# A change to a kernel

A Trainium2 kernel in raw Bass. Each change is traced through the code before it is run; then its result is given, and at the end why.

## The inputs

From the reference program:

~~~python
D_MODEL = 1024
BATCH = 1
SEQ = 256
DEPTH = 1
D_RNN = 1024
RNN_BLOCKS = 16
RNN_BLOCK = D_RNN // RNN_BLOCKS
CONV_W = 4
RGLRU_C = 8.0
N_HEADS = 8
HEAD_DIM = 64
V_DIM = 2 * HEAD_DIM
ATT_QK = N_HEADS * 2 * HEAD_DIM
ATT_V = N_HEADS * V_DIM
Q_BLOCK = 128
N_BRANCH = 2
D_IN = 2 * D_RNN + 2 * ATT_QK + ATT_V + N_BRANCH * D_MODEL
NUM_BUCKETS = 32
MAX_EXACT = NUM_BUCKETS // 2
MAX_DISTANCE = 128
N_EXPERTS = 32
TOP_K = 4
D_FF = D_MODEL
SWIGLU_LIMIT = 7.0
SWIGLU_ALPHA = 1.702
MOE_BLOCK = 128
EPS = 1e-6
NEG_INF = -1e30
kernel_name = 'hybrid_rglru_diffattn_moe_block'
_drawn_inputs = setup_inputs
def setup_inputs(seed: int = 0) -> dict:
    key = jax.random.key(seed)
    ks = jax.random.split(key, 32)
    L = DEPTH
    def nrm(k, shape, scale):
        return jax.random.normal(k, shape, jnp.float32) * scale
    a0 = jax.random.uniform(ks[9], (L, D_RNN), jnp.float32, 0.9, 0.999)
    return {
        'x': nrm(ks[0], (BATCH, SEQ, D_MODEL), 1.0),
        'norm_mix_g': 1.0 + nrm(ks[1], (L, D_MODEL), 0.05),
        'w_in': nrm(ks[2], (L, D_MODEL, D_IN), D_MODEL ** -0.5),
        'conv_w': nrm(ks[3], (L, CONV_W, D_RNN), CONV_W ** -0.5),
        'conv_b': nrm(ks[4], (L, D_RNN), 0.02),
        'w_rg_a': nrm(ks[5], (L, RNN_BLOCKS, RNN_BLOCK, RNN_BLOCK), RNN_BLOCK ** -0.5),
        'b_rg_a': nrm(ks[6], (L, RNN_BLOCKS, RNN_BLOCK), 0.02),
        'w_rg_x': nrm(ks[7], (L, RNN_BLOCKS, RNN_BLOCK, RNN_BLOCK), RNN_BLOCK ** -0.5),
        'b_rg_x': nrm(ks[8], (L, RNN_BLOCKS, RNN_BLOCK), 0.02),
        'lru_lambda': jnp.log(a0) - jnp.log1p(-a0),
        'diff_lambda_q1': nrm(ks[10], (L, HEAD_DIM), 0.1),
        'diff_lambda_k1': nrm(ks[11], (L, HEAD_DIM), 0.1),
        'diff_lambda_q2': nrm(ks[12], (L, HEAD_DIM), 0.1),
        'diff_lambda_k2': nrm(ks[13], (L, HEAD_DIM), 0.1),
        'subln_g': 1.0 + nrm(ks[14], (L, V_DIM), 0.05),
        'rel_bias_table': nrm(ks[15], (NUM_BUCKETS, N_HEADS), 0.3),
        'w_proj_rnn': nrm(ks[16], (L, D_RNN, D_MODEL), D_RNN ** -0.5),
        'w_proj_att': nrm(ks[17], (L, ATT_V, D_MODEL), ATT_V ** -0.5),
        'w_out': nrm(ks[18], (L, D_MODEL, D_MODEL), D_MODEL ** -0.5),
        'norm_ffn_g': 1.0 + nrm(ks[19], (L, D_MODEL), 0.05),
        'w_router': nrm(ks[20], (L, D_MODEL, N_EXPERTS), D_MODEL ** -0.5),
        'b_router': nrm(ks[21], (L, N_EXPERTS), 0.01),
        'w_gate_e': nrm(ks[22], (L, N_EXPERTS, D_MODEL, D_FF), D_MODEL ** -0.5),
        'b_gate_e': nrm(ks[23], (L, N_EXPERTS, D_FF), 0.02),
        'w_up_e': nrm(ks[24], (L, N_EXPERTS, D_MODEL, D_FF), D_MODEL ** -0.5),
        'b_up_e': nrm(ks[25], (L, N_EXPERTS, D_FF), 0.02),
        'w_down_e': nrm(ks[26], (L, N_EXPERTS, D_FF, D_MODEL), D_FF ** -0.5),
        'b_down_e': nrm(ks[27], (L, N_EXPERTS, D_MODEL), 0.02),
        'norm_final_g': 1.0 + nrm(ks[28], (D_MODEL,), 0.05),
    }
def setup_inputs(seed=0):
    import zlib
    import numpy as np
    out = dict(_drawn_inputs(seed))
    spreads = {}
    factors = {'b_rg_a': 20.541,
     'b_rg_x': 14.037,
     'diff_lambda_q1': 4.374,
     'b_gate_e': 6.717,
     'b_up_e': 8.0,
     'b_down_e': 6.354,
     'b_router': 2.73}
    for name, (base, spread) in spreads.items():
        noise = np.random.default_rng([zlib.crc32(name.encode()), seed]).standard_normal(out[name].shape)
        drawn = base * np.exp(spread * noise) if base else spread * noise
        out[name] = __import__('jax').numpy.asarray(drawn.astype(out[name].dtype))
    for name, factor in factors.items():
        out[name] = (out[name] * factor).astype(out[name].dtype)
    return out
~~~

## The kernel

This version passes the check below. Parts that the changes do not touch are left out, as marked.

~~~python
import math
from contextlib import ExitStack
import numpy as np
import concourse.bass as bass
from concourse import mybir
F32 = mybir.dt.float32
BF16 = mybir.dt.bfloat16
I32 = mybir.dt.int32
ALU = mybir.AluOpType
ACT = mybir.ActivationFunctionType
AX_X = mybir.AxisListType.X
P = 128
D = 1024
KC = D // P
T = 256
TT = T // P
H = 8
HD = 64
VD = 128
RB = 64
NBUCKET = 32
NE = 32
TOPK = 4
JB = 64
JOBS = 48
# ... lines 26 to 28 left out
RING = 5
HALVES = 2
WARM = 11
CH = 512
HALF = CH // 2
NQ = 2
HEAD_ROWS = 32
GATE_BANKS = [0, 2, 3, 4, 5, 6, 7, 1]
KQ = KC // NQ
# ... lines 38 to 46 left out
V_CONVW, V_CONVB, V_BA, V_BX, V_LAM, V_SUB, V_FFN = 0, 32, 40, 48, 56, 64, 65
NV = 73
COLUMN = {"xr": 0, "gr": D, "q": 2 * D, "k": 3 * D, "v": 4 * D, "g0": 5 * D, "g1": 6 * D}
BLOCKED = ["k", "gr", "g0", "g1", "prnn", "patt"]
STREAM = [(m, c) for m in ["xr", "v", "q"] for c in range(D // CH)]
# ... lines 52 to 57 stand in the diff
UNITS += [(m, 0, n) for m in BLOCKED for n in range(7)]
# ... lines 59 to 69 stand in the diff
    return unit(BLOCKED[j], n) + 1
def block_out(j, n):
    return unit("k") + (2 * j + n if j < 4 else 4 + j + n)
# ... lines 73 to 110 left out
def hybrid_block(nc, A, out):
    with ExitStack() as ctx:
# ... lines 113 to 117 left out
        WU = sb("w_up_sb", [P, KC, D])
        WD = sb("w_down_sb", [P, KC, D])
        wst = WD[:, :, :].rearrange("p a n -> p (a n)").rearrange("p (s k n) -> p s k n", s=2, k=KC)
        arena = sb("arena", [P, 12, 2048])
# ... lines 122 to 129 left out
        iT = tile(5)
# ... lines 131 to 141 left out
        x2 = tile(8, TT)
# ... lines 143 to 149 left out
        xT = tile(4)
# ... lines 151 to 162 left out
        r_log, r_gt, r_eq, r_rank, r_exp = (rt(64 * n, TT, NE) for n in range(5))
# ... lines 164 to 171 left out
        ident = sb("ident", [P, P])
        ones = sb("ones", [P, T])
# ... lines 174 to 179 left out
        pvT = sb("pvT", [P, NV])
        sp = sb("sp", [P, 8, KC])
        wr = sb("wr", [P, KC, NE])
# ... lines 183 to 202 left out
        ohj = sp[:, :, :].rearrange("p a n -> p (a n)")[:, 0:JOBS]
        ohb = [pvT[:, b * JB // 2:(b + 1) * JB // 2].bitcast(BF16) for b in range(2)]
        edge = [ctx.enter_context(nc.psum_tensor(f"bank{i}", [P, 512], F32)) for i in (0, 1)]
        both = [ctx.enter_context(nc.psum_tensor(f"banks{i}", [P, 2, 512], F32)) for i in (2, 4)]
        last = [ctx.enter_context(nc.psum_tensor(f"bank{i}", [P, 512], F32)) for i in (6, 7)]
        bank = edge + [two[:, n, :] for two in both for n in range(2)] + last
        def halves(ps):
            return ps[:, :].rearrange("p (a b) -> p a b", a=2)
        def quarters(ps):
            return ps[:, :].rearrange("p (a b) -> p a b", a=4)
# ... lines 213 to 217 left out
        turned_bank = [bank[6], bank[6], bank[7], bank[7], bank[6]]
        low_banks = [bank[2], bank[6]]
        value_low = WU[:, KQ:KC, :].rearrange("p a n -> p (a n)").rearrange("p (k n) -> p k n", k=KC)
        value_high = WG[:, KQ:KC, :].rearrange("p a n -> p (a n)").rearrange("p (k n) -> p k n", k=KC)
        token_sums = [WU[:, 0:2, :].rearrange("p a n -> p (a n)")[:, n * CH:(n + 1) * CH].rearrange("p (k t) -> p k t", k=KQ)
                      for n in range(4)]
# ... lines 224 to 232 stand in the diff
        blocks_at = [(WQ[0], WQ[1], WQ[2], DQ[0]), (WQ[0], WQ[3], DQ[3], DQ[2]),
                     (WQ[0], DQ[1], WQ[1], DQ[0]), (WQ[0], WQ[3], DQ[2], UQ),
                     (DQ[0], DQ[1], DQ[3], DQ[2]), (DQ[0], VQ, EQ, DQ[3])]
        sums_at = [(WQ[1], EQ, UQ, DQ[1]), (WQ[3], WQ[2], EQ, UQ), (DQ[1], DQ[3], WQ[2], EQ), (WQ[3], WQ[1], DQ[3], WQ[2]),
                   (DQ[1], EQ, UQ, OQ), (VQ, DQ[1], UQ, OQ)]
        block_tile = [kT, xrT, iT, rT, xcT, xcT]
# ... lines 239 to 244 stand in the diff
        query_quarters = [qT[:, n * KQ:(n + 1) * KQ, ::-1][:, :, t * P:(t + 1) * P] for t in range(TT) for n in range(2)]
# ... lines 246 to 256 left out
        half_loaded = [[sem(f"ring_{n}_loaded_{q}") for q in range(NQ)] for n in range(RING)]
        quarter_loaded = [[sem(f"{name}_quarter_{q}_loaded") for q in range(NQ)] for name in ("first_down", "next_up")]
        last_down_loaded = [[sem(f"last_down_{b}_loaded_{q}") for q in range(NQ)] for b in range(2)]
        dve_order = sem("dve_order")
        x_loaded = [s["x_0_then_block_11_loaded"], s["x_1_then_block_12_loaded"]]
        xr_loaded = [s["first_then_block_22_loaded"], chunk_loaded[0], chunk_loaded[1], s["fourth_then_early_quarter_loaded"]]
        out_loaded = [s["query_b12_then_out_0_loaded"], s["query_b22_then_out_1_loaded"]]
# ... lines 264 to 280 left out
        def _(eng):
            eng.dma_start(hn[:, 0, :], A["x"][0, 0:P, :]).then_inc(x_loaded[0], 16)
            eng.dma_start(gain[:, :], A["norm_mix_g"].rearrange("l (c p) -> (l c) p", p=P)).then_inc(s["gain_then_block_21_loaded"], 16)
            for b in (0, 2, 1, 3):
                rows, col = b // 2 * CH, COLUMN["xr"] + b % 2 * CH
                src = A["w_in"][0][rows:rows + CH, col:col + CH].rearrange("(k p) n -> p k n", p=P)
# ... lines 287 to 292 left out
            def chunk(i):
                m, c = STREAM[i]
                w, col = A["w_in"][0], COLUMN[m] + c * CH
                src = w[:, col:col + CH].rearrange("(k p) n -> p k n", p=P)
                place = value_low if m == "v" else wst[:, c]
# ... lines 298 to 318 left out
            for g, name in enumerate(["w_rg_a", "w_rg_x"]):
                for half in range(2):
                    src = A[name][0].rearrange("(n b) c d -> b c n d", b=2)[half]
                    rows = half ^ g
                    eng.dma_start(gate_blocks[rows * RB:(rows + 1) * RB, g * KC:(g + 1) * KC, :],
                                  src).then_inc(s["gate_inputs_loaded"], 16)
            eng.dma_start(wr[:, :, :], A["w_router"][0].rearrange("(k p) e -> p k e", p=P)
                          ).then_inc(s["low_half_then_late_tables_loaded"], 16)
            eng.dma_start(brb[:, :], broadcast(A["b_router"], NE)).then_inc(s["low_half_then_late_tables_loaded"], 16)
            eng.dma_start(g2T[:, :], A["norm_ffn_g"].rearrange("l (p c) -> (l p) c", c=KC)
                          ).then_inc(s["low_half_then_late_tables_loaded"], 16)
# ... lines 330 to 334 left out
            def whole_load(m, slot, expert):
                src = A[m][0][expert, :, :].rearrange("a (p k) n -> p (a k) n", p=P)
                eng.dma_start(ring[slot][:, :, :], src).then_inc(half_loaded[slot][0], 16)
                eng.sem_inc(half_loaded[slot][1], 16)
            def expert_load(m, slot, q, expert):
                if m == "w_down_e":
                    rows = D // NQ
                    src = A[m][0][expert, q * rows:(q + 1) * rows, :].rearrange("a (p k) n -> p (a k) n", p=P)
                else:
                    src = A[m][0][expert, :, :].rearrange("a (p k) n -> p (a k) n", p=P)[:, q * KQ:(q + 1) * KQ, :]
                eng.dma_start(ring[slot][:, q * KQ:(q + 1) * KQ, :], src).then_inc(half_loaded[slot][q], 16)
            def quarter_load(m, slot, first, expert, done):
                if m == "w_down_e":
                    q = first // KQ
                    src = A[m][0][expert, q * CH:(q + 1) * CH, :].rearrange("a (p k) n -> p (a k) n", p=P)
                    src = src[:, first % KQ:first % KQ + 2, :]
# ... lines 351 to 359 stand in the diff
                                  xcT[half * RB:(half + 1) * RB, first:last, :]).then_inc(swapped, 16)
# ... lines 361 to 363 left out
            for b, place in ((1, query_12), (3, query_22)):
                rows, col = b // 2 * CH, COLUMN["q"] + CH
                eng.dma_start(place, A["w_in"][0][rows:rows + CH, col:col + CH].rearrange("(k p) n -> p k n", p=P)
                              ).then_inc(out_loaded[b // 2], 16)
            eng.wait_ge(s["conv_ready"], 2)
            swap_halves(4, 8, s["gate_inputs_loaded"])
            def steps(m, slot, first, last, expert, done):
                if m == "w_down_e":
                    q = first // KQ
                    src = A[m][0][expert, q * CH:(q + 1) * CH, :].rearrange("(p k) n -> p k n", p=P)
                    src = src[:, first % KQ:last - q * KQ, :]
                else:
                    src = A[m][0][expert, :, :].rearrange("(p k) n -> p k n", p=P)[:, first:last, :]
                eng.dma_start(ring[slot][:, first:last, :], src).then_inc(done, 16)
            def apart(x, m, expert, done):
                k, place = step_apart[x]
                src = A[m][0][expert, :, :].rearrange("(p k) n -> p k n", p=P)
                eng.dma_start(place, src[:, k, :]).then_inc(done, 16)
            def block_load(j, b):
                m = BLOCKED[j]
                w = A[{"prnn": "w_proj_rnn", "patt": "w_proj_att"}[m] if j >= 4 else "w_in"][0]
                rows, col = b // 2 * CH, (COLUMN[m] if j < 4 else 0) + b % 2 * CH
# ... lines 386 to 401 left out
            for copy in range(3):
                rows = slice(copy * NE, (copy + 1) * NE)
# ... lines 404 to 408 left out
            eng.wait_ge(s["unit_done"], block_done(0, 0))
            eng.wait_ge(s["sums_ready"], block_sums(0, 3))
            block_load(1, 0)
            eng.wait_ge(s["unit_done"], block_done(0, 4))
            block_load(2, 2)
            eng.wait_ge(s["unit_done"], block_done(0, 5))
            block_load(2, 1)
            eng.wait_ge(s["unit_done"], block_done(0, 6))
            block_load(2, 3)
            eng.wait_ge(s["unit_done"], block_done(1, 0))
            eng.wait_ge(s["sums_ready"], block_sums(1, 3))
            block_load(2, 0)
            eng.wait_ge(s["unit_done"], block_done(1, 4))
            block_load(3, 1)
            eng.wait_ge(s["unit_done"], block_done(1, 5))
            block_load(3, 3)
            eng.wait_ge(s["unit_done"], block_done(1, 6))
            block_load(3, 2)
            eng.wait_ge(s["unit_done"], block_done(2, 0))
            eng.wait_ge(s["sums_ready"], block_sums(2, 3))
            block_load(3, 0)
            eng.wait_ge(s["unit_done"], block_done(2, 6))
            block_load(4, 0)
            block_load(4, 1)
# ... lines 433 to 440 stand in the diff
            block_load(4, 2)
            eng.wait_ge(s["unit_done"], block_done(3, 5))
            steps("w_gate_e", 0, KQ, KC - 1, 0, half_loaded[0][1])
            steps("w_down_e", 0, KC - 1, KC, 0, s["steps_ahead_loaded"])
            eng.wait_ge(s["head_done"], H)
            block_load(5, 1)
            eng.wait_ge(s["unit_done"], block_done(4, 0))
            eng.wait_ge(s["sums_ready"], block_sums(4, 3))
            block_load(5, 0)
            eng.wait_ge(s["unit_done"], block_done(4, 1))
            eng.wait_ge(s["sums_ready"], block_sums(4, 4))
# ... lines 452 to 465 stand in the diff
            eng.wait_ge(s["unit_done"], block_done(5, 6))
            steps("w_up_e", 3, 1, KQ, 1, half_loaded[3][0])
# ... lines 468 to 488 stand in the diff
                return bass.ds(e, 1)
            MATRICES = ["w_gate_e", "w_up_e", "w_gate_e", "w_up_e", "w_down_e", "w_down_e"]
# ... lines 491 to 537 left out
            for q in range(NQ):
                place_free(more, AHEAD, 4, q)
                rows = A["w_down_e"][0][first, q * CH:(q + 1) * CH, :].rearrange("a (p k) n -> p (a k) n", p=P)
# ... lines 541 to 544 left out
            for h in range(2):
                for q in range(NQ):
                    rows = A["w_down_e"][0][second, q * CH:(q + 1) * CH, h * CH:(h + 1) * CH].rearrange("a (p k) n -> p (a k) n", p=P)
# ... lines 548 to 584 left out
            eng.memset(ohj, 0.0).then_inc(s["job_tiles_cleared"], 1)
            eng.wait_ge(s["job_tiles_cleared"], 1)
# ... lines 587 to 614 left out
        def _(eng):
# ... lines 616 to 712 left out
            for step in range(11):
# ... lines 714 to 724 left out
                if step == 4:
                    eng.wait_ge(s["unit_out"], block_out(1, 2))
                    eng.wait_ge(s["parts_ready"], block_parts(1, 5))
                    eng.activation(xcT[:, :, :], xrT[:, :, :], ACT.Square).then_inc(s["gelu_square"], 1)
                if step == 8:
                    eng.wait_ge(s["gelu_in"], 1)
                    eng.activation(xcT[:, :, :], xcT[:, :, :], ACT.Tanh, scale=GELU_B).then_inc(s["tanh_ready"], 1)
                if step == 9:
                    block_tanh(2)
            eng.wait_ge(s["head_out"], H)
# ... lines 735 to 747 left out
                eng.activation(small[:, t, 3:4], small[:, t, 2:3], ACT.Sqrt).then_inc(s[f"{name}_std"], 1)
            def exps_of_logits(t):
# ... lines 750 to 755 stand in the diff
                eng.wait_ge(s["mixed"], n + 1)
# ... lines 757 to 763 stand in the diff
                eng.activation(by_step(x2p[:, t, :])[:, :, lo // KC:(lo + wide) // KC],
                               columns_of(part), ACT.Copy).then_inc(s["residual_copied"], 1)
            eng.activation(st[:, 0, 0:1], ones[:, 0:1], ACT.Exp)
# ... lines 767 to 771 left out
            eng.activation(table[0:2 * NE], bank[3][0:2 * NE, 0:T], ACT.Copy).then_inc(s["table_out"], 1)
            eng.wait_ge(s["job_table_ready"], 1)
            turns = eng.value_load(jobi[0:1, JOBS:JOBS + 1], min_val=7, max_val=11)
            def one_pair(it, i, another=True):
                def sigmoid(b):
# ... lines 777 to 779 left out
                    eng.activation(sg, gm, ACT.Sigmoid, scale=SWIGLU_ALPHA).then_inc(job["sigmoid"], 1)
                def activation_out(b):
                    eng.wait_ge(job["activation_turned"], it * (2 * BODY) + (2 * i + b + 2))
                    eng.activation(avT[b], quarters(bank[0 if b else 3]), ACT.Copy).then_inc(job["activation_out"], 1)
# ... lines 784 to 832 left out
        def _(eng):
            count = [0]
            def link(ins):
                count[0] += 1
                ins.then_inc(dve_order, 1)
                eng.wait_ge(dve_order, count[0])
# ... lines 839 to 865 left out
            eng.tensor_tensor(token_sums[0], second[:, 0:KQ], second[:, KQ:KC], ALU.add).then_inc(s["token_then_query_sums_ready"], 1)
# ... lines 867 to 869 left out
            eng.tensor_tensor(token_sums[1], token_sums[0], first[:, 0:KQ], ALU.subtract).then_inc(s["token_then_query_sums_ready"], 1)
# ... lines 871 to 875 left out
            eng.tensor_tensor(token_sums[2], first[:, 0:KQ], second[:, 0:KQ], ALU.subtract).then_inc(s["token_then_query_sums_ready"], 1)
# ... lines 877 to 879 left out
            eng.tensor_tensor(token_sums[3], first[:, KQ:KC], token_sums[1], ALU.subtract).then_inc(s["token_then_query_sums_ready"], 1)
# ... lines 881 to 951 left out
            eng.tensor_tensor(query_one, query_12, query_11, ALU.subtract).then_inc(s["token_then_query_sums_ready"], 1)
# ... lines 953 to 974 left out
            eng.tensor_tensor(query_two, query_22, query_one, ALU.subtract).then_inc(s["token_then_query_sums_ready"], 1)
            eng.wait_ge(s["token_then_query_sums_ready"], 6)
            eng.tensor_tensor(query_three, query_two, query_11, ALU.subtract).then_inc(s["token_then_query_sums_ready"], 1)
            eng.wait_ge(s["unit_done"], q_done(2))
            eng.tensor_tensor(query_four, query_21, query_two, ALU.subtract).then_inc(s["token_then_query_sums_ready"], 1)
# ... lines 980 to 1023 left out
            def block_part(j, n):
                if n == 0 or n == 2 and j < 4:
                    return
                _, q12, q21, q22 = block_quarters[j]
                done = {1: 0, 2: 1, 3: 1, 4: 2, 5: 3, 6: 4}[n]
                eng.wait_ge(s["unit_done"], block_done(j, n))
                if n == 1:
                    eng.wait_ge(s["unit_out"], block_out(j, 1))
                    if j > 0:
                        eng.wait_ge(s["scan_ready"], 1)
                    if j == 5:
                        eng.wait_ge(s["prnn_gated"], 4)
                else:
                    eng.wait_ge(s["parts_ready"], block_parts(j, done))
                ps = quarters(block_bank(j, n))
                if n == 2:
                    gated(j, 0, ps)
                    return
                out, part = {1: (q12, q21), 3: (q22, q12), 4: (q22, q22), 5: (q21, q12), 6: (q12, q12)}[n]
                eng.tensor_tensor(out, part, ps, ALU.add).then_inc(s["parts_ready"], 1)
                if j >= 4 and n > 3:
                    eng.wait_ge(s["parts_ready"], block_parts(j, n - 1))
                    quarter = {4: 3, 5: 2, 6: 1}[n]
                    gated(j, quarter, block_quarters[j][quarter])
            def gated(j, quarter, part):
# ... lines 1049 to 1055 left out
                merged = block_quarters[2][quarter]
                eng.tensor_tensor(merged, merged, g, ALU.add).then_inc(s["merged"], 1)
# ... lines 1058 to 1074 left out
            eng.wait_ge(s["unit_out"], unit("q") + 1)
# ... lines 1076 to 1091 left out
            eng.wait_ge(s["multiplier_ready"], 1)
            link(eng.tensor_tensor(iT[:, :, :], iT[:, :, :], rT[:, :, :], ALU.mult))
# ... lines 1094 to 1107 stand in the diff
                s1 = sc[:, b, 0:512].rearrange("p (n k) -> p n k", n=2)
                s0 = sc[:, b, 512:768].rearrange("p (n k) -> p n k", n=2)
# ... lines 1110 to 1115 left out
                eng.tensor_scalar(st[:, b, 0:4], st[:, b, 8:12], -1.0, None, ALU.mult
                                  ).then_inc(s["scores_ready"], 1)
# ... lines 1118 to 1183 left out
            token_sum(5, 2)
            block_part(4, 6)
# ... lines 1186 to 1215 stand in the diff
                blocks = slice(lo // P, (lo + wide) // P)
                eng.wait_ge(s["ffn_turned"], n + 1)
                eng.tensor_copy(xT[:, blocks, t * P:(t + 1) * P], quarters(turned_bank[n])[:, 0:wide // P]
                                ).then_inc(s["ffn_high_out"], 1)
            def top(t):
# ... lines 1221 to 1227 stand in the diff
                fourth = r_max[:, t, TOPK - 1:TOPK]
                link(eng.tensor_scalar(r_gt[:, t, :], r_log[:, t, :], fourth, None, ALU.is_gt))
                eng.tensor_scalar(r_eq[:, t, :], r_log[:, t, :], fourth, None, ALU.is_equal)
# ... lines 1231 to 1235 left out
                eng.tensor_tensor(r_mask[:, t, :], r_gt[:, t, :], r_rank[:, t, :], ALU.add
                                  ).then_inc(s["mask_ready"], 1)
# ... lines 1238 to 1242 left out
            def select_first(t):
                eng.wait_ge(s["mask_ready"], t + 1)
                link(eng.tensor_scalar(r_gate[:, t, 0:2], r_mask[:, t, 0:2], small[:, t, 4:5], None, ALU.mult))
                eng.wait_ge(s["slots_done"], t + 1)
                for b in range(2):
                    ins = eng.tensor_scalar(sel[:, t, b * JB:(b + 1) * JB], iota_slot[:, 0:JB], slot_place[t][:, b:b + 1],
                                            r_gate[:, t, b:b + 1], ALU.is_equal, ALU.mult)
                return ins
            def select(t, jobs):
                for b in range(2):
                    ins = eng.tensor_scalar(sel[:, t, b * JB:(b + 1) * JB], iota_slot[:, 0:JB], jcol[:, t, jobs[b]],
                                            small[:, t, 4:5], ALU.is_equal, ALU.mult)
                return ins
            def input_in(q, ps, done, first=0, count=KQ):
# ... lines 1257 to 1276 stand in the diff
            top(1)
            choose(1)
            select_first(1).then_inc(job["selection"], 1)
# ... lines 1280 to 1400 left out
        def _(eng):
# ... lines 1402 to 1535 left out
            def block_product(j, n):
# ... lines 1537 to 1571 left out
                for f in range(KQ):
                    for k in range(KQ):
                        ins = eng.matmul(ps[:, f * P:(f + 1) * P], w[:, k, f * P:(f + 1) * P], tokens[:, k, :],
                                         start=(n in (0, 1, 3, 4) and f == 0 and k == 0), stop=(k == KQ - 1),
                                         skip_group_check=True)
# ... lines 1577 to 1630 left out
            for n in range(4):
                rows = slice(n * HEAD_ROWS, (n + 1) * HEAD_ROWS)
                eng.matmul(bank[2 + n][:, :], ones[rows, 0:P], orr[rows], start=True, stop=True
                           ).then_inc(s["heads_summed"], 1)
            block_product(4, 5)
# ... lines 1636 to 1656 stand in the diff
                eng.wait_ge(s["mixed"], n + 1)
                if n == 1:
                    eng.wait_ge(s["ffn_low_out"], 1)
                if n == 3:
                    eng.wait_ge(s["ffn_low_out"], 2)
                if n == 4:
                    eng.wait_ge(s["ffn_high_out"], 1)
                for k in range(wide // P):
                    ins = eng.transpose(turned_bank[n][:, k * P:(k + 1) * P], x2[:, t, lo + k * P:lo + (k + 1) * P],
                                        ident[:, :])
# ... lines 1667 to 1673 stand in the diff
                eng.wait_ge(s["router_scaled"], 1)
                eng.wait_ge(s["ffn_high_out"], 1)
                logits(0, range(KC)).then_inc(s["logits_done"], 1)
            def logits_second():
                eng.wait_ge(s["ffn_low_out"], 2)
                logits(1, range(0, 4))
            def slots_first():
                eng.wait_ge(s["triangle_ready"], 2)
                eng.wait_ge(s["mask_ready"], 1)
                eng.matmul(slot_place[0], tri, r_mask[:, 0, :], start=True, stop=True).then_inc(s["slots_done"], 1)
# ... lines 1684 to 1693 left out
            def gather_two(n, t):
                for c in range(2):
                    ins = eng.matmul(low_banks[n][:, c * P:(c + 1) * P], x2p[:, t, (2 * n + c) * P:(2 * n + c + 1) * P],
                                     sel[:, t, :], start=(t == 0 and c == 0), stop=(t == TT - 1), skip_group_check=True)
# ... lines 1698 to 1709 stand in the diff
            eng.wait_ge(s["early_selection"], 1)
# ... lines 1711 to 1718 left out
            eng.wait_ge(s["mask_ready"], 2)
# ... lines 1720 to 1722 left out
            eng.wait_ge(s["residual_copied"], len(PIECES))
# ... lines 1724 to 1741 left out
            def contraction(it, i, x, b, ps, q, between={}):
                w = ring[pair_slot(i, x)]
                if (i, x, q) == (0, 3, 1):
                    eng.wait_ge(s["fourth_then_early_quarter_loaded"], 32)
                if (i, x) == (0, 7):
# ... lines 1747 to 1753 stand in the diff
                    step = w[:, k, :]
                    if i == 0 and x in step_apart and step_apart[x][0] == k:
                        eng.wait_ge(s["last_steps_loaded" if k else "first_steps_loaded"], 32)
                        step = step_apart[x][1]
                    ins = pair(ps, xgT[:, k, b * JB:(b + 1) * JB], step, start=(k == 0), stop=False)
                ins.then_inc(job["half_used"], 1)
            def down(it, i, x, b, ps, q):
# ... lines 1761 to 1767 stand in the diff
                ins.then_inc(job["half_used"], 1)
            def add_bias(b, row, ps, done, swap=0):
                pair(ps, ohb[b], bpart[:, row, :], swap=swap, start=False, stop=True).then_inc(job[done], 1)
# ... lines 1771 to 1787 left out
            eng.wait_ge(job["expert_onehot"], 1)
            add_bias(0, 0, bank[0], "gate_done")
            eng.wait_ge(s["overflow_ready"], 1)
            for copy in range(3):
                rows = slice(copy * NE, (copy + 1) * NE)
# ... lines 1793 to 1957 left out
~~~

## The check

Each version is built for the chip and then run in the instruction-level simulator with its race detector on. The run must end, and the outputs must be finite and agree with the reference within bounds. A version can fail by a data race, a semaphore race, a deadlock, NaN or inf, wrong values, a read of memory that it has not written, or a refusal by the build. The simulator fills memory that was never written with NaN and refuses most reads of bytes that still belong to an earlier tile.

## Change 1, to the kernel above

~~~diff
--- before.py
+++ after.py
@@ -52,6 +52,7 @@
 XR_ORDER = (0, 2, 4, 1, 3, 6, 5)
 Q_ORDER = (0, 4, 2, 1, 3, 5, 6)
 CONV_ORDER = (2, 3, 0, 1)
+OUT_ORDER = (0, 4, 2, 1, 6, 3, 5)
 UNITS = [("xr", 0, n) for n in XR_ORDER]
 UNITS += [(m, c, b) for m, c in STREAM[2:4] for b in range(4)]
 UNITS += [("q", 0, n) for n in Q_ORDER]
@@ -59,11 +60,13 @@
 SUMS_OF_XR, PARTS_OF_XR = 6, 6
 SUMS_OF_VALUE, PARTS_OF_VALUE = SUMS_OF_XR + 4, PARTS_OF_XR + 7
 PARTS_OF_QUERY = PARTS_OF_VALUE + 6
-PIECES = [(0, 0, CH), (0, CH, CH), (1, 0, CH), (1, CH, CH // 2), (1, CH + CH // 2, CH // 2)]
+PIECES = [(0, CH, CH), (0, 0, CH), (1, 0, CH), (1, CH, CH // 2), (1, CH + CH // 2, CH // 2)]
 def unit(name, n=0):
     return [i for i, (m, _, _) in enumerate(UNITS) if m == name][n]
 def q_done(n):
     return unit("q") + Q_ORDER.index(n) + 1
+def out_block_done(n):
+    return OUT_ORDER.index(n) + 1
 def xr_done(n):
     return XR_ORDER.index(n) + 1
 def block_done(j, n):
@@ -224,9 +227,9 @@
         part_one, part_five, part_two_sum, part_sum = (WU[:, 2 + n // 2, n % 2 * CH:(n % 2 + 1) * CH] for n in range(4))
         weight_sums = [WG[:, 2 * n:2 * n + 2, :].rearrange("p a n -> p (a n)").rearrange("p (k n) -> p k n", k=KQ)
                        for n in range(2)] + [wst[:, 1, 0:KQ, :], wst[:, 1, KQ:KC, :]]
-        out_weights = [wst[:, 0], WU[:, 0:KQ, :].rearrange("p a n -> p (a n)").rearrange("p (k n) -> p k n", k=KC)]
         WQ = [WG[:, 2 * n:2 * n + 2, :].rearrange("p a n -> p (a n)").rearrange("p (k n) -> p k n", k=KQ) for n in range(4)]
         DQ = [wst[:, n // 2, n % 2 * KQ:(n % 2 + 1) * KQ, :] for n in range(4)]
+        TQ = WU[:, 0:2, :].rearrange("p a n -> p (a n)").rearrange("p (k n) -> p k n", k=KQ)
         UQ = WU[:, 2:4, :].rearrange("p a n -> p (a n)").rearrange("p (k n) -> p k n", k=KQ)
         EQ, OQ, VQ = tile(8, KQ), tile(0, KQ), tile(10, KQ)
         xr_blocks, xr_two = (DQ[0], DQ[2], DQ[1], DQ[3]), EQ
@@ -239,6 +242,13 @@
         block_tokens = [hT, hT, hT, hT, yrT, yaT]
         att_sums = [arena[:, 7, n * CH:(n + 1) * CH].rearrange("p (k t) -> p k t", k=KQ) for n in range(4)]
         block_token_sums = [token_sums] * 5 + [att_sums]
+        out_11, out_12, out_21, out_22 = DQ[0], TQ, DQ[1], DQ[2]
+        out_one, out_two, out_three, out_four = TQ, UQ, DQ[0], DQ[1]
+        out_sums = [arena[:, 9, n * CH:(n + 1) * CH].rearrange("p (k t) -> p k t", k=KQ) for n in range(4)]
+        out_part = arena[:, 11, 3 * CH:4 * CH]
+        merged_of = [[iT[:, n * KQ:(n + 1) * KQ, t * P:(t + 1) * P] for n in range(2)] for t in range(TT)]
+        out_bank = [bank[n] for n in (0, 2, 0, 3, 1, 0, 1)]
+        piece_bank = [bank[0], bank[1], None, bank[0], bank[2]]
         query_11, query_12, query_21, query_22 = DQ[0], EQ, DQ[1], tile(9, KQ)
         query_one, query_two, query_three, query_four = EQ, DQ[2], DQ[3], DQ[1]
         query_bank = [bank[n] for n in (0, 3, 0, 4, 2, 5, 2)]
@@ -351,9 +361,9 @@
                 else:
                     src = A[m][0][expert, :, :].rearrange("a (p k) n -> p (a k) n", p=P)[:, first:first + 2, :]
                 eng.dma_start(ring[slot][:, first:first + 2, :], src).then_inc(done, 16)
-            def out_chunk(c):
-                eng.dma_start(out_weights[c], A["w_out"][0][:, c * CH:(c + 1) * CH].rearrange("(k p) n -> p k n", p=P)
-                              ).then_inc(out_loaded[c], 16)
+            def out_load(place, rows, cols, done):
+                src = A["w_out"][0][rows * CH:(rows + 1) * CH, cols * CH:(cols + 1) * CH]
+                eng.dma_start(place, src.rearrange("(k p) n -> p k n", p=P)).then_inc(done, 16)
             def swap_halves(first, last, swapped):
                 for half in range(2):
                     eng.dma_start(xcS[(1 - half) * RB:(2 - half) * RB, first:last, :],
@@ -433,8 +443,6 @@
             eng.wait_ge(s["unit_done"], block_done(3, 1))
             eng.wait_ge(s["sums_ready"], block_sums(3, 4))
             expert_load("w_gate_e", 0, 0, slice(0, 1))
-            eng.wait_ge(s["scores_ready"], H)
-            apart(3, "w_up_e", 1, s["first_steps_loaded"])
             eng.wait_ge(s["unit_done"], block_done(3, 2))
             block_load(4, 3)
             eng.wait_ge(s["unit_done"], block_done(3, 3))
@@ -452,14 +460,17 @@
             block_load(5, 2)
             eng.wait_ge(s["unit_done"], block_done(4, 2))
             block_load(5, 3)
+            eng.wait_ge(s["unit_done"], block_done(4, 6))
+            out_load(out_12, 0, 0, out_loaded[1])
+            out_load(out_22, 1, 0, out_loaded[1])
             eng.wait_ge(s["unit_done"], block_done(5, 1))
             eng.wait_ge(s["sums_ready"], block_sums(5, 4))
-            out_chunk(0)
+            out_load(out_11, 0, 1, out_loaded[0])
             eng.wait_ge(s["unit_done"], block_done(5, 2))
             for t in range(TT):
                 eng.dma_start(x2[:, t, :], A["x"][0, t * P:(t + 1) * P, :]).then_inc(s["x_again_loaded"], 16)
-            eng.wait_ge(s["unit_done"], block_done(5, 3))
-            out_chunk(1)
+            eng.wait_ge(out_loaded[0], 32)
+            out_load(out_21, 1, 1, out_loaded[0])
             eng.wait_ge(s["unit_done"], block_done(5, 5))
             steps("w_gate_e", 2, 1, KQ, 1, half_loaded[2][0])
             steps("w_gate_e", 2, 0, 1, 2, s["steps_ahead_loaded"])
@@ -468,21 +479,29 @@
             steps("w_up_e", 3, 0, 1, 3, s["steps_ahead_loaded"])
             eng.wait_ge(s["merged"], 4)
             expert_load("w_gate_e", 2, 1, slice(1, 2))
-            expert_load("w_down_e", 4, 1, slice(1, 2))
-            quarter_load("w_up_e", 3, KQ + 2, slice(1, 2), s["fourth_then_early_quarter_loaded"])
+            quarter_load("w_down_e", 4, KQ + 2, slice(1, 2), s["steps_ahead_loaded"])
             eng.wait_ge(s["bias_row_terms"], 13)
             steps("w_up_e", 1, KQ, KC - 1, 0, half_loaded[1][1])
             steps("w_up_e", 1, KC - 1, KC, 2, s["steps_ahead_loaded"])
-            eng.wait_ge(s["out_done"], 3)
-            expert_load("w_down_e", 4, 0, slice(1, 2))
-            eng.wait_ge(s["out_done"], len(PIECES))
-            expert_load("w_up_e", 1, 0, slice(0, 1))
+            eng.wait_ge(s["out_done"], out_block_done(4))
+            quarter_load("w_up_e", 1, 0, slice(0, 1), s["steps_ahead_loaded"])
+            eng.wait_ge(s["out_done"], out_block_done(1))
+            eng.wait_ge(s["token_then_query_sums_ready"], 16)
+            quarter_load("w_up_e", 1, 2, slice(0, 1), half_loaded[1][0])
+            eng.wait_ge(s["out_done"], out_block_done(6))
+            quarter_load("w_down_e", 4, KQ, slice(1, 2), half_loaded[4][1])
+            eng.wait_ge(s["out_done"], out_block_done(3))
+            quarter_load("w_up_e", 3, KQ + 2, slice(1, 2), s["fourth_then_early_quarter_loaded"])
+            quarter_load("w_down_e", 4, 0, slice(1, 2), s["steps_ahead_loaded"])
+            eng.wait_ge(s["out_done"], out_block_done(5) + 1)
+            quarter_load("w_down_e", 4, 2, slice(1, 2), half_loaded[4][0])
             apart(0, "w_gate_e", 0, s["last_steps_loaded"])
             apart(1, "w_up_e", 0, s["last_steps_loaded"])
             eng.wait_ge(s["ffn_turned"], len(PIECES))
             eng.wait_ge(s["residual_copied"], len(PIECES))
             quarter_load("w_up_e", 3, KQ, slice(1, 2), half_loaded[3][1])
             eng.wait_ge(s["logits_done"], 2)
+            apart(3, "w_up_e", 1, s["first_steps_loaded"])
             apart(2, "w_gate_e", 1, s["first_steps_loaded"])
             def expert_of(n):
                 e = eng.value_load(jobi[0:1, n:n + 1] if isinstance(n, int) else jobi[0:1, bass.ds(n, 1)], min_val=0, max_val=NE - 1)
@@ -750,6 +769,17 @@
                 eng.wait_ge(s["top_ready"], t + 1)
                 eng.activation(r_exp[:, t, :], r_log[:, t, :], ACT.Exp, bias=r_nmx[:, t:t + 1]
                                ).then_inc(s["route_exps"], 1)
+            eng.wait_ge(s["low_half_then_late_tables_loaded"], 16 * 13)
+            for k in range(KC):
+                ins = eng.activation(wr[:, k, :], wr[:, k, :], ACT.Copy, scale=pvT[:, V_FFN + k:V_FFN + k + 1])
+            ins.then_inc(s["router_scaled"], 1)
+            eng.wait_ge(s["job_tiles_cleared"], 1)
+            for copy in range(3):
+                rows = slice(copy * NE, (copy + 1) * NE)
+                ins = eng.activation(ohj[rows, 0:NE], ident[rows, rows], ACT.Copy)
+            ins.then_inc(s["router_scaled"], 1)
+            eng.wait_ge(s["out_done"], out_block_done(0))
+            eng.activation(out_part, out_bank[0][:, :], ACT.Copy, scale=0.5).then_inc(s["unit_out"], 1)
             eng.wait_ge(s["merged"], 4)
             for n, (t, lo, wide) in enumerate(PIECES):
                 part = x2[:, t, lo:lo + wide]
@@ -757,7 +787,7 @@
                 square(part, t, (0, 1, 0, 1, 5)[n], n, s["mixed_squared"], junk[:, 0:wide])
                 if n in (0, 2):
                     eng.wait_ge(s["ffn_turned"], n + 1)
-                    eng.activation(xT[:, 0:4, t * P:(t + 1) * P], quarters(turned_bank[n]), ACT.Copy
+                    eng.activation(xT[:, lo // P:(lo + wide) // P, t * P:(t + 1) * P], quarters(turned_bank[n]), ACT.Copy
                                    ).then_inc(s["ffn_low_out"], 1)
                 if n in (1, 4):
                     root(t, "mixed")
@@ -1094,14 +1124,14 @@
             block_part(0, 1)
             block_sum(0, 3)
             scan(range(KC)).then_inc(s["scan_ready"], 1)
+            block_part(0, 3)
             block_sum(1, 0)
+            block_part(0, 4)
             block_sum(1, 1)
-            block_part(0, 3)
+            block_part(0, 5)
             block_sum(1, 2)
-            block_part(0, 4)
+            block_part(0, 6)
             block_sum(1, 3)
-            block_part(0, 5)
-            block_part(0, 6)
             def scores_in(h):
                 b = h % 2
                 eng.wait_ge(s["scores_done"], h + 1)
@@ -1186,30 +1216,46 @@
             token_sum(5, 3)
             eng.wait_ge(s["unit_out"], block_out(3, 2))
             eng.wait_ge(s["tanh_ready"], 3)
-            for n in range(1, 7):
-                block_part(5, n)
-            eng.wait_ge(s["low_half_then_late_tables_loaded"], 16 * 13)
-            eng.tensor_tensor(wr[:, :, :], wr[:, :, :],
-                              pvT[:, V_FFN:V_FFN + KC].rearrange("p (k a) -> p k a", a=1).to_broadcast([P, KC, NE]),
-                              ALU.mult).then_inc(s["router_scaled"], 1)
-            eng.wait_ge(s["job_tiles_cleared"], 1)
-            for copy in range(3):
-                rows = slice(copy * NE, (copy + 1) * NE)
-                ins = eng.tensor_copy(ohj[rows, 0:NE], ident[rows, rows])
-            link(ins)
+            def out_sum(out, a, b, op):
+                eng.tensor_tensor(out, a, b, op).then_inc(s["token_then_query_sums_ready"], 1)
+            (merged_11, merged_12), (merged_21, merged_22) = merged_of
+            mixed_low, mixed_high = x2[:, 1, 0:CH], x2[:, 1, CH:D]
+            block_part(5, 1)
+            block_part(5, 2)
+            eng.wait_ge(out_loaded[1], 48)
+            eng.wait_ge(out_loaded[0], 32)
+            out_sum(out_one, out_12, out_11, ALU.subtract)
+            block_part(5, 3)
+            eng.wait_ge(s["token_then_query_sums_ready"], 9)
+            out_sum(out_two, out_22, out_one, ALU.subtract)
+            block_part(5, 4)
+            block_part(5, 5)
+            eng.wait_ge(s["merged"], 3)
+            out_sum(out_sums[0], merged_21, merged_22, ALU.add)
+            block_part(5, 6)
+            eng.wait_ge(s["token_then_query_sums_ready"], 11)
+            out_sum(out_sums[1], out_sums[0], merged_11, ALU.subtract)
+            eng.wait_ge(s["merged"], 4)
+            eng.wait_ge(s["token_then_query_sums_ready"], 12)
+            out_sum(out_sums[3], merged_12, out_sums[1], ALU.subtract)
+            eng.wait_ge(s["x_again_loaded"], 16 * TT)
+            eng.wait_ge(s["out_done"], out_block_done(4))
+            eng.scalar_tensor_tensor(out=mixed_low, in0=out_bank[4][:, :], scalar=0.5, in1=mixed_low, op0=ALU.mult,
+                                     op1=ALU.add).then_inc(s["token_then_query_sums_ready"], 1)
+            eng.wait_ge(s["token_then_query_sums_ready"], 10)
+            out_sum(out_three, out_two, out_11, ALU.subtract)
             def expert_onehot(b, n):
                 eng.tensor_scalar(ohb[b], ones[:, 0:JB], ohj[:, n], None, ALU.mult).then_inc(job["expert_onehot"], 1)
-            eng.wait_ge(s["merged"], 4)
-            expert_onehot(0, slice(0, 1))
             def mean_square(t, name, count):
                 eng.wait_ge(s[f"{name}_squared"], count)
                 eng.tensor_scalar(small[:, t, 2:3], small[:, t, 0:1], small[:, t, 1:2], EPS, ALU.add, ALU.add
                                   ).then_inc(s[f"{name}_ms"], 1)
             def mix(n):
                 t, lo, wide = PIECES[n]
-                eng.wait_ge(s["out_done"], n + 1)
+                eng.wait_ge(s["out_done"], {0: out_block_done(2), 1: out_block_done(6), 3: out_block_done(5),
+                                            4: out_block_done(5) + 1}[n])
                 part = x2[:, t, lo:lo + wide]
-                eng.scalar_tensor_tensor(out=part, in0=bank[n % 2][:, 0:wide], scalar=0.5, in1=part, op0=ALU.mult,
+                eng.scalar_tensor_tensor(out=part, in0=piece_bank[n][:, 0:wide], scalar=0.5, in1=part, op0=ALU.mult,
                                          op1=ALU.add).then_inc(s["mixed"], 1)
             def turned_out(n):
                 t, lo, wide = PIECES[n]
@@ -1221,7 +1267,7 @@
                 eng.wait_ge(s["mixed_std"], t + 1)
                 link(eng.reciprocal(small[:, t, 4:5], small[:, t, 3:4]))
                 eng.wait_ge(s["logits_done"], t + 1)
-                link(eng.scalar_tensor_tensor(out=r_log[:, t, :], in0=bank[1][:, t * NE:(t + 1) * NE],
+                link(eng.scalar_tensor_tensor(out=r_log[:, t, :], in0=bank[1 - t][:, t * NE:(t + 1) * NE],
                                               scalar=small[:, t, 4:5], in1=brb[:, :], op0=ALU.mult, op1=ALU.add))
                 link(eng.max(r_max[:, t, :], r_log[:, t, :]))
             def choose(t):
@@ -1257,20 +1303,35 @@
                 scale = g2T[:, q * KQ + first:q * KQ + first + count].rearrange("p (c a) -> p c a", a=1).to_broadcast([P, count, P])
                 eng.tensor_tensor(xgT[:, q * KQ + first:q * KQ + first + count, :], quarters(ps)[:, 0:count], scale,
                                   ALU.mult).then_inc(done, 1)
-            eng.wait_ge(s["x_again_loaded"], 16 * TT)
+            def out_part_sum(n, scale):
+                return eng.scalar_tensor_tensor(out=out_part, in0=out_bank[n][:, :], scalar=0.5, in1=out_part, op0=ALU.mult,
+                                                op1=ALU.add)
             mix(0)
+            eng.wait_ge(out_loaded[0], 48)
+            out_sum(out_four, out_21, out_two, ALU.subtract)
+            eng.wait_ge(s["unit_out"], block_out(5, 1) + 1)
+            eng.wait_ge(s["out_done"], out_block_done(1))
+            out_part_sum(1, 0.5).then_inc(s["token_then_query_sums_ready"], 1)
+            out_sum(out_sums[2], merged_11, merged_21, ALU.subtract)
+            eng.wait_ge(s["token_then_query_sums_ready"], 17)
+            link(eng.tensor_tensor(x2[:, 0, 0:CH], x2[:, 0, 0:CH], out_part, ALU.add))
             mix(1)
+            eng.wait_ge(s["router_scaled"], 2)
+            expert_onehot(0, slice(0, 1))
             turned_out(1)
             mean_square(0, "mixed", 2)
+            eng.wait_ge(s["out_done"], out_block_done(3))
+            link(out_part_sum(3, 0.5))
+            eng.tensor_tensor(mixed_low, mixed_low, out_part, ALU.add).then_inc(s["mixed"], 1)
+            link(eng.tensor_tensor(mixed_high, mixed_high, out_part, ALU.add))
+            mix(3)
             top(0)
             choose(0)
-            mix(2)
-            select_first(0).then_inc(s["early_selection"], 1)
-            mix(3)
             turned_out(3)
             eng.wait_ge(s["mixed_squared"], 4)
             link(eng.tensor_scalar(small[:, 1, 6:7], small[:, 1, 0:1], small[:, 1, 1:2], EPS, ALU.add, ALU.add))
             mix(4)
+            select_first(0).then_inc(s["early_selection"], 1)
             turned_out(4)
             eng.wait_ge(s["mixed_squared"], 5)
             eng.tensor_tensor(small[:, 1, 2:3], small[:, 1, 6:7], small[:, 1, 5:6], ALU.add).then_inc(s["mixed_ms"], 1)
@@ -1636,21 +1697,22 @@
             block_product(4, 6)
             for n in range(7):
                 block_product(5, n)
+            (merged_11, merged_12), (merged_21, merged_22) = merged_of
             def out_product(n, between={}):
-                t, lo, wide = PIECES[n]
-                c = lo // CH
-                eng.wait_ge(out_loaded[c], 32)
-                if n >= 2:
-                    eng.wait_ge(s["mixed"], n - 1)
-                if n == 3:
-                    eng.wait_ge(s["mask_ready"], 1)
-                for k in range(KC):
+                tokens, w = ((merged_11, out_11), (out_sums[1], out_two), (merged_12, out_21), (out_sums[2], out_three),
+                             (out_sums[0], out_one), (merged_22, out_four), (out_sums[3], out_22))[n]
+                for k in range(KQ):
                     if k in between:
                         between[k]()
-                    if n == 0:
-                        eng.wait_ge(s["merged"], 4 if k >= KQ else 1)
-                    ins = eng.matmul(bank[n % 2][:, 0:wide], iT[:, k, t * P:(t + 1) * P],
-                                     out_weights[c][:, k, lo - c * CH:lo - c * CH + wide], start=(k == 0), stop=(k == KC - 1))
+                    ins = eng.matmul(out_bank[n][:, :], tokens[:, k, :], w[:, k, :], start=(n not in (2, 6) and k == 0),
+                                     stop=(k == KQ - 1), skip_group_check=True)
+                ins.then_inc(s["out_done"], 1)
+            def out_last_half(h, between={}):
+                for k in range(KQ):
+                    if k in between:
+                        between[k]()
+                    ins = eng.matmul(piece_bank[3 + h][:, 0:CH // 2], merged_22[:, k, :],
+                                     out_four[:, k, h * CH // 2:(h + 1) * CH // 2], start=(k == 0), stop=(k == KQ - 1))
                 ins.then_inc(s["out_done"], 1)
             def turn_mixed(n):
                 t, lo, wide = PIECES[n]
@@ -1667,7 +1729,7 @@
                 ins.then_inc(s["ffn_turned"], 1)
             def logits(t, steps):
                 for k in steps:
-                    ins = eng.matmul(bank[1][:, t * NE:(t + 1) * NE], xT[:, k, t * P:(t + 1) * P], wr[:, k, :],
+                    ins = eng.matmul(bank[1 - t][:, t * NE:(t + 1) * NE], xT[:, k, t * P:(t + 1) * P], wr[:, k, :],
                                      start=(k == 0), stop=(k == KC - 1))
                 return ins
             def logits_first():
@@ -1698,12 +1760,28 @@
                 return ins
             def keep_busy():
                 for _ in range(2):
-                    eng.matmul(bank[0][:, :], ones[:, 0:JB].bitcast(BF16), ones[:, :].bitcast(BF16), start=True, stop=True)
+                    eng.matmul(bank[1][:, :], ones[:, 0:JB].bitcast(BF16), ones[:, :].bitcast(BF16), start=True, stop=True)
+            eng.wait_ge(out_loaded[0], 32)
+            eng.wait_ge(s["merged"], 1)
             out_product(0)
+            eng.wait_ge(s["token_then_query_sums_ready"], 11)
+            out_product(4)
+            eng.wait_ge(out_loaded[0], 48)
+            eng.wait_ge(s["merged"], 4)
+            eng.wait_ge(s["unit_out"], block_out(5, 1) + 1)
+            out_product(2)
+            eng.wait_ge(s["token_then_query_sums_ready"], 12)
             out_product(1, {2: lambda: turn_mixed(0)})
-            out_product(2, {2: lambda: turn_mixed(1), 5: logits_first})
-            out_product(3, {1: slots_first, 3: lambda: turn_mixed(2)})
-            out_product(4, {3: lambda: turn_mixed(3), 5: logits_second})
+            eng.wait_ge(s["token_then_query_sums_ready"], 14)
+            out_product(6)
+            eng.wait_ge(s["token_then_query_sums_ready"], 18)
+            out_product(3, {2: lambda: turn_mixed(1)})
+            eng.wait_ge(s["mixed"], 1)
+            out_last_half(0)
+            turn_mixed(2)
+            logits_first()
+            out_last_half(1, {1: lambda: turn_mixed(3), 3: logits_second})
+            slots_first()
             eng.wait_ge(s["ffn_high_out"], 2)
             logits(1, range(4, 6))
             turn_mixed(4)
@@ -1747,7 +1825,7 @@
                     eng.wait_ge(quarter_loaded[1][q], 16)
                 eng.wait_ge(half_loaded[pair_slot(i, x)][q], pair_turn(it, i, x))
                 if (i, x) in ((0, 6), (0, 7), (1, 3)):
-                    eng.wait_ge(s["steps_ahead_loaded"], 16 * 4)
+                    eng.wait_ge(s["steps_ahead_loaded"], 16 * 7)
                 for k in range(q * KQ, (q + 1) * KQ):
                     for work in between.get(k, ()):
                         work(ins)
@@ -1761,7 +1839,7 @@
                 w = ring[pair_slot(i, x)]
                 if (i, x) == (0, 4):
                     eng.wait_ge(quarter_loaded[0][q], 16)
-                    eng.wait_ge(s["steps_ahead_loaded"], 16 * 4)
+                    eng.wait_ge(s["steps_ahead_loaded"], 16 * 7)
                 eng.wait_ge(half_loaded[pair_slot(i, x)][q], pair_turn(it, i, x))
                 for k in range(q * KQ, (q + 1) * KQ):
                     ins = pair(ps, block_of(avT[b], k), w[:, k, :], swap=b, start=(k == 0), stop=False)
~~~

### Trace

1. Hunks in order.
 - Constants: `OUT_ORDER`, `out_block_done`, and `PIECES` with its first two entries swapped.
 - Buffers: `TQ` = WU[:,0:2], `out_*` on DQ/TQ/UQ, `out_sums` in arena 9, `out_part` in arena 11, `out_bank` and `piece_bank`.
 - Sync queue: `out_load` replaces `out_chunk`. `apart(3)` moves late. The loads into slots 4 and 1 are cut into quarters on `steps_ahead_loaded` and `half_loaded`; the slot 3 quarter on `fourth_then_early_quarter_loaded` only moves later.
 - Scalar: router scale, `ohj` copies and the `out_part` copy are added; the xT blocks follow `lo`.
 - Vector: block 0 parts and block 1 sums are interleaved; out sums, partial sums and `mix` are rewritten; logits use `bank[1 - t]`.
 - Tensor: seven products, with the fifth in two halves; keep_busy uses bank 1.
 - Both `steps_ahead_loaded` waits go from 16*4 to 16*7.

2. Is the algebra right? The loads put rows 0, cols 0 in `out_12` and rows 0, cols 1 in `out_11`, so "column 1" is the high half. one = B12-B11, two = B22-one, three = two-B11, four = B21-two. The token sums are S1 = A21+A22, S2 = S1-A11, S3 = A11-A21, S4 = A12-S2. Products 0 and 2 share bank 0 and give A11·B11+A12·B21. That is piece 0, (0, CH, CH), which `mix(0)` takes. `out_part` = 0.5·(P0+P1); x2[0, low] gets it plus bank 1 = P4+P6. `mixed_low` gets P4, P0+P1 and P3. `mixed_high` gets P0+P1+P3 and the two halves of A22·four. All four match the seven-product scheme.

3. `token_then_query_sums_ready` ends at 8 before this part (four token sums, four query sums). New values: one 9, two 10, S1 11, S2 12, S4 13, `mixed_low` 14, three 15, four 16, `out_part_sum(1)` 17, S3 18. Product 4 waits 11, product 1 waits 12, product 6 waits 14, product 3 waits 18. Product 6 adds into bank 1 only after `mixed_low` has read P4 at 14. Product 2 adds into bank 0 only after the scalar copy, `block_out(5, 1) + 1`. Closed.

4. Are the weight buffers free? TQ held `token_sums`, and product (4,6) is the last of jobs 0 to 4; the load waits `block_done(4, 6)`. DQ[2] is in neither list of job 5. DQ[0] is loaded under the same two waits as the old wst[:,0]. UQ is rewritten after `block_part(5, 3)`, which matches the old wait for `out_chunk(1)`. `out_three` overwrites `out_11` after `out_block_done(4)` = 2, which covers product 0. `out_loaded[1]` reaches 48 = 16+16+16. `out_loaded[0]` reaches 32 before its third DMA is issued. These close.

5. Does `sum0` read finished quarters? `gated(5, ·)` runs in quarter order 0, 3, 2, 1. With token-major quarters, as in `query_quarters`, `merged` ≥ 3 covers both quarters of token block 1. S4 reads `merged_12` after 4. What else lives in arena 9 and 11, and which bank `block_bank(5, 6)` is, are in lines left out; nothing is rested on them.

6. Deadlock walk for the tail. Order of out_done: product 0 →1, 4 →2, 2 →3, 1 →4, 6 →5, 3 →6, halves →7, 8. Vector `mix(0)` needs 3, `out_part_sum(1)` needs 4, `mix(1)` needs 5, the P3 part 6, `mix(3)` 7. `turn_mixed(1)` in product 3 needs mixed 2, given after 5. `top(0)` needs `logits_first`, issued after half 0. `select_first(0)` needs `slots_first`, issued after half 1, and the vector queue has passed `mix(4)` by then. No cycle. Bank 0 is reused by half 0 after mixed ≥ 1, bank 2 by half 1 after 18, bank 1 by logits 0 after mixed 2, bank 0 by logits 1 after mixed 4 inside half 1. Closed.

7. Scalar additions: `ohj` copies use 32-row slices at starts 0, 32 and 64, and `expert_onehot` waits `router_scaled` ≥ 2. `expert_onehot(0)` writes pvT columns 0 to 31, while the scale reads columns from 65. Legal and ordered.

8. Now the expert loads. `ring[4]` is WD: DQ[3] = steps 6-7, DQ[2] = 4-5, DQ[0] = 0-1, DQ[1] = 2-3. The loads wait merged 4, product 6, product 3 and count 8 respectively, so overwriting is safe. Slot 1 is WU: steps 0-1 (TQ) wait product 4, steps 2-3 (UQ) wait product 1 and sum 16. Also safe to overwrite.

9. Count of `steps_ahead_loaded`: w_down slot 0 step 7, w_gate slot 2 step 0, w_up slot 3 step 0, w_up slot 1 step 7, then w_down slot 4 steps 6-7, w_up slot 1 steps 0-1, w_down slot 4 steps 0-1. That is 7, which matches 16*7.

10. Who waits before reading slot 1 steps 0-1? These bytes are written by `quarter_load("w_up_e", 1, 0, slice(0, 1), s["steps_ahead_loaded"])`, expert 0. They are read in `contraction(0, i=0, x=1, q=0)` at k = 0 and 1: `apart(1, "w_up_e", 0, ...)` ties x = 1 to this same matrix. For (0,1), q=0 the waits are:
 - `(i, x, q) == (0, 3, 1)`: no.
 - `(0, 7)`: no.
 - `half_loaded[1][0]`: yes. Its 16 comes from `quarter_load("w_up_e", 1, 2, ..., half_loaded[1][0])`, which is steps 2-3 only.
 - `if (i, x) in ((0, 6), (0, 7), (1, 3))`: no, so 16*7 is not awaited.

11. Does an earlier wait on the tensor queue cover it? The other printed wait on `steps_ahead_loaded` is at `(0, 4)` in `down`, which needs activations from gate and up, hence follows (0,1). (0,6), (0,7) and (1,3) read later experts in refilled slots, also later. `last_steps_loaded` counts `apart(0)` and `apart(1)`, not this DMA, and is only met at the step apart.

12. Does issue order on the sync queue help? Steps 0-1 are issued before steps 2-3. The Trainium skill, "DMA: Bandwidth & Descriptors", says two DMAs through the same engine are not ordered and that only a DMA's own full completion count shows its data has landed. So the completion of steps 2-3 does not order the read of steps 0-1. Before the change one `expert_load` covered the whole half on `half_loaded[1][0]`. The suspicion stands.

13. Same question for slot 4: its steps 0-1 and 6-7 are on `steps_ahead_loaded` as well, but down matrices come at (0,4) or after it, and (0,4) waits 16*7. Closed. Slot 3 steps 6-7: (0,3,1) waits 32. Closed. `apart(3)`: `first_steps_loaded` ≥ 32 still counts both. Closed.

14. Weighing: the arithmetic, the sum counts and the tail order hold. The fault found is the read of WU[:,0:2] by the first up contraction, with no printed wait on the DMA that fills it. It is missing on every schedule even if the data normally lands in time. A wait in the omitted tensor lines could cover it, but none is printed. The forecast is a data race between that DMA write and the matmul read.

Verdict before the run: it fails with a data race (chance of passing: 27 in 100).

### Result

The version passed the check. It also gave the right result on a Trainium2 chip.

## Why change 1 passed

A near version failed with a data race:

~~~text
PsumBankConflict: PSUM bank conflict (core 0): DVE READ(bank1) and the earlier PE WRITE(bank1) both use PSUM bank 1, partitions 0-31, and nothing orders them: the earlier instruction is PE instruction #1125 and engine DVE is only synchronized with PE instructions through #1116.
Prior Instruction I-3813 :  PE Matmult out=[dt.float32@bank1_set+32:[[512, 128], [1, 32]]] in=[dt.float32@wr_set+96:[[256, 128], [1, 32]], dt.float32@arena_set+9088:[[24576, 128], [1, 128]]] start_tensor_calc=False stop_tensor_calc=False tile_size=(128, 128) tile_position=(0, 0) 
[cut]
~~~

From that version to this one:

~~~diff
--- before.py
+++ after.py
@@ -1268,5 +1268,5 @@
                 link(eng.reciprocal(small[:, t, 4:5], small[:, t, 3:4]))
                 eng.wait_ge(s["logits_done"], t + 1)
-                link(eng.scalar_tensor_tensor(out=r_log[:, t, :], in0=bank[1][:, t * NE:(t + 1) * NE],
+                link(eng.scalar_tensor_tensor(out=r_log[:, t, :], in0=bank[1 - t][:, t * NE:(t + 1) * NE],
                                               scalar=small[:, t, 4:5], in1=brb[:, :], op0=ALU.mult, op1=ALU.add))
                 link(eng.max(r_max[:, t, :], r_log[:, t, :]))
@@ -1730,5 +1730,5 @@
             def logits(t, steps):
                 for k in steps:
-                    ins = eng.matmul(bank[1][:, t * NE:(t + 1) * NE], xT[:, k, t * P:(t + 1) * P], wr[:, k, :],
+                    ins = eng.matmul(bank[1 - t][:, t * NE:(t + 1) * NE], xT[:, k, t * P:(t + 1) * P], wr[:, k, :],
                                      start=(k == 0), stop=(k == KC - 1))
                 return ins
@@ -1761,5 +1761,5 @@
             def keep_busy():
                 for _ in range(2):
-                    eng.matmul(bank[0][:, :], ones[:, 0:JB].bitcast(BF16), ones[:, :].bitcast(BF16), start=True, stop=True)
+                    eng.matmul(bank[1][:, :], ones[:, 0:JB].bitcast(BF16), ones[:, :].bitcast(BF16), start=True, stop=True)
             eng.wait_ge(out_loaded[0], 32)
             eng.wait_ge(s["merged"], 1)
~~~

The place most easily broken is the router's logits in PSUM. Vector now runs `mix(3)` before `top(0)`, so its read of the token-0 logits comes late. TensorE goes on to `out_last_half(1, {1: lambda: turn_mixed(3), 3: logits_second})`, where `logits_second` waits only for `ffn_low_out` and `mixed` has counted nothing after `top(0)`.

The near version kept both token blocks in bank 1. Its message names a PE matmul into `bank1_set+32`, 32 columns, with `wr_set+96`: token block 1, step 3, inside `logits_second`. The DVE read of bank 1 is likely that of `top(0)`. Different columns do not help: the skill page on PSUM says to guard by bank and quadrant, and the message says the same.

In the old kernel `top(0)` stood before `mix(2)`, and `out_product(4)` waited for `mixed` at 3 before `logits_second`, which covered the read. Here `bank[1 - t]` sends block 1 to bank 0, last read by `mix(3)`, and `turn_mixed(3)` waits for that `mixed`. `keep_busy` moves to bank 1, away from the live block-1 logits. It likely follows `slots_first`, whose `mask_ready` wait comes after `top(0)`; its call is not printed.

The trace in hindsight. Step 12 went wrong. It took "two DMAs are not ordered" as the whole rule. The DMA page also says that each engine's semaphore increment is a strongly ordered write, landing only after every earlier write from that engine. `quarter_load("w_up_e", 1, 0, ...)` and then `quarter_load("w_up_e", 1, 2, ..., half_loaded[1][0])` leave the same queue, both with 128 partitions outermost, so both use all 16 engines. The later one's full count therefore covers the earlier one's bytes; the page's example of completion that is not FIFO has a later DMA on fewer engines. That the checker credits this is likely, not shown by a message. So the fault named in steps 12 and 14 is not one in the passing version; the waits that step 10 lists are read correctly.

Step 6 is right on the reuses it lists, block-1 logits in bank 0 after `mixed` at 4 included, but it never asked whether the `top(0)` read of bank 1 was over before `keep_busy` wrote there, nor said why the logits had to be split over two banks. The operands `bank[1 - t]` and the new order of `mix(3)` and `top(0)` showed that this was the point to test.

To carry over. When a reader is moved behind a counted step on Vector, recheck every TensorE write into its PSUM bank that relied on that count, other columns included. Before calling an earlier DMA unwaited, check whether a later one from the same queue, on all 16 engines, is awaited in full.
